# A change to a kernel

A Trainium2 kernel in raw Bass. Each change is traced through the code before it is run; then its result is given, and at the end why.

## The inputs

From the reference program:

~~~python
D_MODEL = 2048
BATCH = 1
SEQ = 256
DEPTH = 1
MLA_HEADS = 8
MLA_Q_RANK = 512
MLA_KV_RANK = 256
MLA_NOPE_DIM = 128
MLA_ROPE_DIM = 64
MLA_V_DIM = 128
MLA_QK_DIM = MLA_NOPE_DIM + MLA_ROPE_DIM
MLA_Q_BLOCK = 128
MOBA_HEADS = 8
MOBA_HEAD_DIM = 128
MOBA_BLOCK = 256
MOBA_TOPK = 3
MOBA_Q_CHUNK = 32
MLA_WIDTH = MLA_HEADS * MLA_V_DIM
MOBA_WIDTH = MOBA_HEADS * MOBA_HEAD_DIM
MIX_WIDTH = MLA_WIDTH + MOBA_WIDTH
IN_SPLITS = (MLA_Q_RANK, MLA_KV_RANK, MLA_ROPE_DIM, MOBA_WIDTH, MOBA_WIDTH, MOBA_WIDTH)
IN_PROJ_DIM = sum(IN_SPLITS)
FFN_DIM = 5632
ROPE_THETA = 10000.0
NORM_EPS = 1e-6
NEG_INF = -1e30
kernel_name = "hymba_mla_moba_macaron_block"
_drawn_inputs = setup_inputs
def setup_inputs(seed: int = 0) -> dict:
    key = jax.random.key(seed)
    ks = jax.random.split(key, 24)
    def w(k, fan_in, fan_out):
        return jax.random.normal(k, (DEPTH, fan_in, fan_out), jnp.float32) * fan_in ** -0.5
    def g(k, n):
        return 1.0 + 0.02 * jax.random.normal(k, (DEPTH, n), jnp.float32)
    return {
        "x": jax.random.normal(ks[0], (BATCH, SEQ, D_MODEL), jnp.float32),
        "ffn1_pre_g": g(ks[1], D_MODEL),
        "ffn1_w_gate": w(ks[2], D_MODEL, FFN_DIM),
        "ffn1_w_up": w(ks[3], D_MODEL, FFN_DIM),
        "ffn1_w_down": w(ks[4], FFN_DIM, D_MODEL),
        "ffn1_post_g": g(ks[5], D_MODEL),
        "mix_pre_g": g(ks[6], D_MODEL),
        "w_in": w(ks[7], D_MODEL, IN_PROJ_DIM),
        "mla_q_norm_g": g(ks[8], MLA_Q_RANK),
        "mla_kv_norm_g": g(ks[9], MLA_KV_RANK),
        "mla_w_uq": w(ks[10], MLA_Q_RANK, MLA_HEADS * MLA_QK_DIM),
        "mla_w_ukv": w(ks[11], MLA_KV_RANK, MLA_HEADS * (MLA_NOPE_DIM + MLA_V_DIM)),
        "mla_out_g": g(ks[12], MLA_WIDTH),
        "moba_out_g": g(ks[13], MOBA_WIDTH),
        "w_out": w(ks[14], MIX_WIDTH, D_MODEL),
        "mix_post_g": g(ks[15], D_MODEL),
        "ffn2_pre_g": g(ks[16], D_MODEL),
        "ffn2_w_gate": w(ks[17], D_MODEL, FFN_DIM),
        "ffn2_w_up": w(ks[18], D_MODEL, FFN_DIM),
        "ffn2_w_down": w(ks[19], FFN_DIM, D_MODEL),
        "ffn2_post_g": g(ks[20], D_MODEL),
    }
def setup_inputs(seed=0):
    import zlib
    import numpy as np
    out = dict(_drawn_inputs(seed))
    spreads = {}
    factors = {'ffn1_pre_g': 3.056,
     'ffn1_post_g': 4.423,
     'mla_q_norm_g': 6.387,
     'mla_kv_norm_g': 4.056,
     'mla_out_g': 22.667,
     'moba_out_g': 21.73,
     'mix_post_g': 10.629,
     'ffn2_pre_g': 19.875,
     'ffn2_post_g': 35.069}
    for name, (base, spread) in spreads.items():
        noise = np.random.default_rng([zlib.crc32(name.encode()), seed]).standard_normal(out[name].shape)
        drawn = base * np.exp(spread * noise) if base else spread * noise
        out[name] = __import__('jax').numpy.asarray(drawn.astype(out[name].dtype))
    for name, factor in factors.items():
        out[name] = (out[name] * factor).astype(out[name].dtype)
    return out
~~~

## The kernel

This version passes the check below. Parts that the changes do not touch are left out, as marked.

~~~python
from collections import namedtuple
from contextlib import ExitStack
import numpy as np
import concourse.bass as bass
from concourse import mybir
P = 128
TILES = 2
TOKENS = P * TILES
D = 2048
DC = D // P
FFN = 5632
FB = 256
# ... lines 13 to 15 left out
HD = 128
ROPE = 64
Q_RANK, KV_RANK = 512, 256
QC, KVC = Q_RANK // P, KV_RANK // P
# ... lines 20 to 26 stand in the diff
UNITS = (N_FB - DENSE) // 2
PAIRS, D_PAIRS = 5, 3
W_CHUNKS, D_CHUNKS = 2 * PAIRS, 2 * D_PAIRS
PLAIN_CHUNKS = (DC - W_CHUNKS) // 2
OPERAND, D_OPERAND, PLAIN_WIDTH = PAIRS * BANK, D_PAIRS * BANK, PLAIN_CHUNKS * BANK
# ... lines 32 to 38 left out
GU1 = 0
DOWN1 = GU1 + 4 * N_FB
DP = 32
IN = DOWN1 + DP
# ... lines 43 to 47 left out
PIECES = DOWN2 + DP
# ... lines 49 to 65 left out
G_ROWS = 4 * DC + QC + KVC
# ... lines 67 to 78 left out
def piece(first, i=0, step=0):
    return Piece(first + step * i, first % RAW, fills_before(first) + (step // RAW) * i, first % 2)
# ... lines 81 to 106 left out
D_GROUPS = 4
# ... lines 108 to 110 left out
SIDE_A11, SIDE_SUMS, SIDE_REST = range(3)
QUAD_AT = {R22: 0, R11: 1, R21: 2, R12: 3}
# ... lines 113 to 119 stand in the diff
            return stack.enter_context(nc.sbuf_tensor(name, shape, dt))
        def sem(name):
            return ctx.enter_context(nc.semaphore(name))
        sb("align_pad", [P, ALIGN_PAD // 4])
        with ExitStack() as s:
            normed = sb("normed", [P, PAIRS, 4, P], F32, s)
            normed_sum = sb("normed_sum", [P, PAIRS, 4, P], F32, s)
# ... lines 127 to 136 left out
        with ExitStack() as s:
            act_hi = sb("act_hi", [P, DC, TOKENS], F32R, s)
            act_lo = sb("act_lo", [P, DC, TOKENS], F32R, s)
        with ExitStack() as s:
            side_hi = sb("side_hi", [P, D_CHUNKS, TOKENS], F32R, s)
            side_lo = sb("side_lo", [P, D_CHUNKS, TOKENS], F32R, s)
# ... lines 143 to 187 left out
        with ExitStack() as s:
            xT = sb("xT", [P, DC, TOKENS], F32, s)
# ... lines 190 to 203 left out
        turn_in = sb("turn_in", [P, TILES, BANK])
# ... lines 205 to 207 left out
        gain_row = sb("gain_row", [P, D])
# ... lines 209 to 225 left out
        gain = sb("gain", [P, G_ROWS])
        rs = sb("rs", [P, 10, TILES])
        minus_half = sb("minus_half", [P, TILES])
# ... lines 229 to 240 stand in the diff
        raw_landed = [sem(f"raw_landed{s}") for s in range(RAW)]
        stored = sem("stored")
# ... lines 243 to 247 left out
        mix_hi_half = sem("mix_hi_half")
        mix_lo_half = sem("mix_lo_half")
# ... lines 250 to 264 left out
        tab_scaled = sem("tab_scaled")
        rot_step = sem("rot_step")
# ... lines 267 to 273 stand in the diff
        down_half_lo = sem("down_half_lo")
        chunk_lo_ready = sem("chunk_lo_ready")
# ... lines 276 to 289 left out
        norm_step = sem("norm_step")
# ... lines 291 to 331 left out
        def turn_at(turn, k, j):
            bank = ((0, 6, 4, 6) if turn == 2 else (6, 6, 4, 6))[k] + j // 2
            return banks[:, bank, (j % 2) * TOKENS:(j % 2 + 1) * TOKENS]
# ... lines 335 to 350 left out
        def raw_of(pc):
            return first_raw[:, :] if isinstance(pc.index, int) and pc.index == IN else raw[:, pc.slot, :]
        def made_at(index):
            if not isinstance(index, int):
                return index + 1
            return {IN - 2: IN, IN - 1: IN + 1, IN: IN - 1}.get(index, index + 1)
        def cut_row(t, chunks, width):
            return t[:, 0:chunks * width].rearrange("p (c n) -> p c n", c=chunks)
        def split_free(pc):
            free = {IN + 2: IN - 1, IN + 3: IN, GU2 - 1: OUT + 3, GU2: GU2 - 2, GU2 + 1: OUT + 3, GU2 + 2: GU2 - 1,
                    GU2 + 3: GU2 + 1}
            return free.get(pc.index, pc.index - 1) if isinstance(pc.index, int) else pc.index - 1
        def act_count(turn, k, j, t=None):
            first = {0: 0, 1: DC, 2: DC + 24, 3: 2 * DC + 24}[turn]
# ... lines 365 to 369 left out
        def quads_turned(turn, k, t=None):
            first = {1: 0, 2: 6, 3: 10}[turn]
            if turn == 2:
                return first + k + 1
            return first + (2 * t + k + 1 if k < 2 else 4 + k - 1)
# ... lines 375 to 381 stand in the diff
            at = DOWN_QUAD_AT[q] * D_OPERAND
            return raw[:, :, :].rearrange("p s n -> p (s n)")[:, at:at + D_OPERAND]\
# ... lines 384 to 392 left out
        def pair_act(op, a):
            if op == O_P1:
                return a11_hi[:, a, :], a11_lo[:, a, :]
            if op in (O_P2, O_P4):
                t = 0 if op == O_P2 else 1
                return act_hi[:, 2 * a + 1, tile_of(t)], act_lo[:, 2 * a + 1, tile_of(t)]
# ... lines 399 to 488 left out
        def _(sp):
            def raw_free(pc):
                if not (isinstance(pc.index, int) and pc.index < RAW):
                    sp.wait_ge(lo_ready, pc.index - RAW + 1)
            def load(pc, width=PIECE):
                raw_free(pc)
                sp.dma_start(raw[:, pc.slot, 0:width], stream[bass.ds(pc.index, 1), :, 0:width]
                             .rearrange("o p n -> (o p) n")).then_inc(raw_landed[pc.slot], 16)
# ... lines 497 to 510 left out
            def load_ahead(stage, n):
                sp.dma_start(ahead[:, n, :], stream[stage + 4 * (DENSE - 1) + n, :, :]).then_inc(ahead_landed[n], 16)
# ... lines 513 to 535 left out
            def load_units(stage):
                load_ahead(stage, 0)
                load_plain(stage, FIRST, L_D)
                sp.wait_ge(rs_ready, rs_of(R_PRE1 if stage == GU1 else R_PRE2))
# ... lines 540 to 570 left out
            def load_down(stage, n):
                pc = down_piece_of(stage, n)
                sp.dma_start(raw[:, pc.slot, :], stream[pc.index, :, :]).then_inc(plain_landed[pc.split], 16)
# ... lines 574 to 580 left out
            def load_down_stage(stage, gain_row_use):
# ... lines 582 to 586 left out
                for n in range(1, D_STEPS):
# ... lines 588 to 591 left out
                    elif n == 24 and stage == DOWN1:
                        sp.wait_ge(hid_lo_ready, 20)
                        sp.dma_start(first_raw[:, :], stream[IN, :, :])\
                          .then_inc(raw_landed[piece(IN).slot], 16)
                    elif n == 12 and stage == DOWN1:
                        sp.dma_start(tab[:, :, :], rope.rearrange("(t p) n -> p t n", p=P)).then_inc(tab_landed, 16)
# ... lines 598 to 619 left out
            def load_mix_first():
                sp.wait_ge(down_lo_ready, D_STEPS)
                for n in range(1, RAW):
# ... lines 623 to 625 left out
                    sp.dma_start(raw[:, pc.slot, :], stream[pc.index, :, :]).then_inc(raw_landed[pc.slot], 16)
            def load_row_late(n, stage):
                sp.wait_ge(piece_used, stage)
                sp.dma_start(gain_row[:, :], post_gains[n, :].partition_broadcast(P)).then_inc(gain_row_landed, 16)
            def load_gain_row(n, uses):
                sp.wait_ge(y_scaled, uses)
                sp.dma_start(gain_row[:, :], post_gains[n, :].partition_broadcast(P)).then_inc(gain_row_landed, 16)
            def load_tokens(first, end, landed):
                sp.dma_start(xT[:, first:end, :], xT_in[:, first:end, :]).then_inc(landed, 16)
# ... lines 635 to 650 stand in the diff
            load(piece(RAW))
            for t in range(TILES):
# ... lines 653 to 655 left out
            load_units(GU1)
# ... lines 657 to 677 left out
        def _(pool):
# ... lines 679 to 691 left out
            def step(ins):
                ins.then_inc(var_ready, 1)
# ... lines 694 to 747 left out
        def _(act):
            def take_high(pc, width=PIECE):
                act.wait_ge(raw_landed[pc.slot], 16 * (pc.fills + 1))
                if isinstance(pc.index, int) and pc.index == IN:
                    act.wait_ge(hid_lo_ready, 24)
                elif isinstance(pc.index, int) and pc.index == IN + 1:
                    act.wait_ge(side_ready, 3 * D_GROUPS)
                elif not (isinstance(pc.index, int) and pc.index < 2):
                    act.wait_ge(piece_used, split_free(pc))
                nc.scalar.activation(split_of(pc)[0][:, 0:width], raw_of(pc)[:, 0:width], ACT.Copy)\
                  .then_inc(hi_ready, 1)
# ... lines 759 to 764 stand in the diff
                    act.wait_ge(quad_turned, quads_turned(turn, k))
                for j in chunks:
                    c = 4 * k + j
                    nc.scalar.activation(act_split(turn, c)[0], turned_chunk(turn, c), ACT.Copy,
                                         scale=gain[:, DC * turn + c:DC * turn + c + 1]).then_inc(act_hi_ready, 1)
            def turn_high_tile(turn, t, k):
                act.wait_ge(quad_turned, quads_turned(turn, k, t))
                for j in range(4):
                    c = 4 * k + j
                    nc.scalar.activation(act_hi[:, c, tile_of(t)], turned_tile(k, j), ACT.Copy,
                                         scale=gain[:, DC * turn + c:DC * turn + c + 1]).then_inc(act_hi_ready, 1)
            def border_high(first, turn, square_tile):
# ... lines 777 to 780 left out
                take_high(piece(first + 2))
# ... lines 782 to 784 left out
                take_high(piece(first + 3))
# ... lines 786 to 914 left out
            def keep_hidden(stage, b):
                first = T_GU1 if stage == GU1 else T_GU2
# ... lines 917 to 919 left out
            def high_part(n, first, end, done):
                pc = piece(n)
                cols = slice(first * BANK, end * BANK)
                nc.scalar.activation(w_hi[:, pc.split, cols], raw[:, n, cols], ACT.Copy).then_inc(done, 1)
            def gate_up(stage, turn):
# ... lines 925 to 931 stand in the diff
                    turn_high(turn, 0, (1,))
# ... lines 933 to 951 stand in the diff
                    act.wait_ge(raw_landed[2], 16)
                    high_part(2, 2, 4, hi_ready)
                    turn_high(turn, 3)
                    act.wait_ge(raw_landed[3], 16)
# ... lines 956 to 958 left out
                    take_high(piece(stage + 4))
                for t in range(TILES):
                    if turn == 0:
                        act.wait_ge(rows_landed[t], 16)
# ... lines 963 to 969 stand in the diff
                take_high(piece(stage + 7))
                keep_hidden(stage, 0)
                take_high(piece(stage + 8))
                act.wait_ge(norm_step, 5 * ffn(stage) + 5)
                nc.scalar.copy(pair_hi[:, :, :, :], normed_sum[:, :, :, :]).then_inc(pair_hi_ready, 1)
                take_high(piece(stage + 9))
                gate(stage, 1, 1)
                nc.scalar.copy(a11_hi[:, :, :], normed[:, :, A11, :]).then_inc(pair_hi_ready, 1)
                take_high(piece(stage + 10))
                operand_high(stage, FIRST, O_P3)
                take_high(piece(stage + 11))
# ... lines 981 to 994 left out
            def take_high_down(pc):
                act.wait_ge(plain_landed[pc.split], 16 * (pc.fills + 1))
                act.wait_ge(piece_used, pc.index - 1)
                nc.scalar.activation(w_hi[:, pc.split, :], raw[:, pc.slot, :], ACT.Copy).then_inc(hi_ready, 1)
            def take_high_halves(pc):
                act.wait_ge(plain_landed[pc.split], 16 * (pc.fills + 1))
                act.wait_ge(piece_used, pc.index - 1)
# ... lines 1002 to 1005 left out
            def hid_high_down(pc, n):
                if n:
                    act.wait_ge(piece_used, pc.index - 1)
# ... lines 1009 to 1021 left out
            def side_high(stage, group, k):
# ... lines 1023 to 1027 left out
                if k == SIDE_SUMS:
                    act.wait_ge(side_summed, 3 * (D_GROUPS * down(stage) + group) + 3)
                    ins = nc.scalar.copy(sums_hi[:, :, :, :], side_sums(group)[:, :, :, :])
                else:
                    ins = nc.scalar.copy(side_of(side_hi, k), hid_side(group, k))
                ins.then_inc(side_hi_ready, 1)
# ... lines 1034 to 1045 left out
            def take_high_last(pc):
                act.wait_ge(piece_used, pc.index - 1)
# ... lines 1048 to 1101 left out
            def keep_qk(j):
                act.wait_ge(turned, T_QK + 1 + j)
                for t in range(TILES):
                    ins = nc.scalar.copy(qkT[:, bass.ds(4 * j, 4), tile_of(t)],
                                         banks[:, 4 + t, :].rearrange("p (h n) -> p h n", h=4))
                ins.then_inc(kept, 1)
            def latent_high(first, chunks, bank, g):
                for c in range(chunks):
                    nc.scalar.activation(lat_hi[:, first + c, :],
                                         banks[:, bank + c // 2, (c % 2) * TOKENS:(c % 2 + 1) * TOKENS],
                                         ACT.Copy, scale=gain[:, g + c:g + c + 1]).then_inc(lat_hi_ready, 1)
# ... lines 1113 to 1116 left out
            def keep_q2(j):
                act.wait_ge(turned, T_UQ + j + 1)
                for t in range(TILES):
                    b = banks[:, 4 + t, :].rearrange("p (h n) -> p h n", h=4)
                    nc.scalar.copy(q2T[:, 2 * j:2 * j + 2, tile_of(t)], b[:, 0:2, :])
                    ins = nc.scalar.copy(q2pT[:, j, tile_of(t)], b[:, 2, :])
                ins.then_inc(kept, 1)
            def keep_k2(j):
                act.wait_ge(turned, T_UKV + j + 1)
                for t in range(TILES):
                    b = banks[:, 4 + t, :].rearrange("p (h n) -> p h n", h=4)
                    ins = nc.scalar.copy(k2T[:, 2 * j:2 * j + 2, tile_of(t)], b[:, 0:2, :])
                ins.then_inc(kept, 1)
# ... lines 1130 to 1155 left out
            def take_high_half(pc, half, first_half=None):
                cols = slice(half * PIECE // 2, (half + 1) * PIECE // 2)
                if half == 0:
                    act.wait_ge(raw_landed[pc.slot], 16 * (pc.fills + 1))
                    act.wait_ge(piece_used, pc.index - 1)
                ins = nc.scalar.activation(w_hi[:, pc.split, cols], raw[:, pc.slot, cols], ACT.Copy)
                if half == 1:
                    ins.then_inc(hi_ready, 1)
                elif first_half is not None:
                    ins.then_inc(first_half, 1)
# ... lines 1166 to 1228 left out
            def mix_out():
                take_high(piece(OUT + 2))
                turn_high(2, 2)
                take_high(piece(OUT + 3))
                turn_high(2, 3)
                for n in range(1, OUT_BLOCKS):
                    take_high(piece(OUT + 4 * n))
                    take_high(piece(OUT + 4 * n + 1))
                    for t in range(TILES):
# ... lines 1238 to 1244 stand in the diff
            border_high(IN, 1, lambda t: square_down(DOWN1, 1, t))
            mix_in()
# ... lines 1247 to 1249 left out
            take_high(piece(GU2))
            take_high(piece(GU2 + 1))
# ... lines 1252 to 1257 left out
        def _(dve):
            def take_low(pc, width=PIECE):
                dve.wait_ge(hi_ready, made_at(pc.index))
                if isinstance(pc.index, int) and pc.index == IN:
                    dve.wait_ge(hid_lo_ready, 28)
                elif isinstance(pc.index, int) and pc.index == IN + 1:
                    dve.wait_ge(down_used, D_STEPS)
                hi, lo = split_of(pc)
                nc.vector.tensor_tensor(lo[:, 0:width], raw_of(pc)[:, 0:width], hi[:, 0:width], ALU.subtract)\
                  .then_inc(lo_ready, 1)
# ... lines 1268 to 1275 left out
            def turn_low(turn, k, chunks=range(4)):
                for j in chunks:
# ... lines 1278 to 1282 left out
                    nc.vector.scalar_tensor_tensor(
                        out=act_split(turn, c)[1], in0=turned_chunk(turn, c),
                        scalar=gain[:, DC * turn + c:DC * turn + c + 1], in1=act_split(turn, c)[0], op0=ALU.mult, op1=ALU.subtract).then_inc(act_ready, 1)
            def multiply_hidden(stage, b, bank):
                turns, job, before = (T_GU1, R_PRE1, 0) if stage == GU1 else (T_GU2, R_PRE2, N_FB)
                if not (isinstance(b, int) and b == 0):
                    dve.wait_ge(turned, b + turns)
                for t in range(TILES):
                    dve.wait_ge(silu_ready, b * 2 + (2 * before + t + 1))
                    nc.vector.scalar_tensor_tensor(
                        out=hid[:, t, :], in0=banks[:, bank + t, FB:], scalar=rs[:, job, t:t + 1],
                        in1=silu[:, t, :], op0=ALU.mult, op1=ALU.mult).then_inc(taken, 1)
# ... lines 1295 to 1311 left out
            def sum2(stage, v):
                dve.wait_ge(sum3_landed, per_unit(stage, v.u, 16, 16))
                nc.vector.tensor_tensor(quad_raw(R11), quad_raw(R11), quad_raw(R22), ALU.add).then_inc(sum_ready, 1)
            def sum4(stage, v):
                dve.wait_ge(sum_ready, per_unit(stage, v.u, 2, 1))
                nc.vector.tensor_tensor(quad_raw(R21), quad_raw(R21), quad_raw(R11), ALU.add).then_inc(sum_ready, 1)
# ... lines 1318 to 1350 left out
            def unit(stage, v, last=False):
# ... lines 1352 to 1364 left out
                multiply_hidden(stage, far_block(before), FAR_BANK)
# ... lines 1366 to 1371 left out
            def spread_rs(stage):
                job = R_PRE1 if stage == GU1 else R_PRE2
                for t in range(TILES):
                    ins = nc.vector.tensor_scalar(rs_rows[:, t, :], ident[:, :], 0.0, rs[:, job, t:t + 1],
                                                  ALU.mult, ALU.add)
                ins.then_inc(rs_spread, 1)
                nc.vector.reciprocal(inv[:, 0, :], rs[:, job, :]).then_inc(inv_ready, 1)
                dve.wait_ge(inv_ready, 2 * ffn(stage) + 1)
# ... lines 1380 to 1397 stand in the diff
                return normed_sum[:, :, n, :]
            def sum_pairs(stage):
                dve.wait_ge(norm_step, 5 * ffn(stage) + 2)
# ... lines 1401 to 1404 left out
                nc.vector.tensor_tensor(sum_at(S4), at(A21), at(A22), ALU.subtract).then_inc(norm_step, 1)
            def sum_pairs_on(stage):
                dve.wait_ge(norm_step, 5 * ffn(stage) + 3)
                nc.vector.tensor_tensor(sum_at(S2), sum_at(S4), at(A11), ALU.subtract).then_inc(norm_step, 1)
                dve.wait_ge(norm_step, 5 * ffn(stage) + 4)
                nc.vector.tensor_tensor(sum_at(S4), at(A12), sum_at(S2), ALU.add).then_inc(norm_step, 1)
# ... lines 1411 to 1414 left out
            def split_a11(stage):
                dve.wait_ge(pair_hi_ready, 2 * ffn(stage) + 2)
                nc.vector.tensor_tensor(a11_lo[:, :, :], normed[:, :, A11, :], a11_hi[:, :, :], ALU.subtract)\
                  .then_inc(pair_ready, 1)
            def add_residual(job, turn, scale_tile, following):
                def add(k, t):
# ... lines 1421 to 1424 left out
                    nc.vector.scalar_tensor_tensor(
                        out=rows[:, t, quarter(k)], in0=scaled[:, t, quarter(k)], scalar=rs[:, job, t:t + 1],
                        in1=rows[:, t, quarter(k)], op0=ALU.mult, op1=ALU.add).then_inc(rows_ready, 1)
# ... lines 1428 to 1472 left out
            def finish():
                def add_part(t, n):
# ... lines 1475 to 1477 left out
                    nc.vector.tensor_scalar(var[:, R_POST2, t:t + 1], sumsq[:, t, 1 + n:2 + n], 4.0 / D,
                                            var[:, R_POST2, t:t + 1], ALU.mult, ALU.add).then_inc(last_var_ready, 1)
                    nc.vector.tensor_tensor(scaled[:, t, quarter(2 + n)], banks[:, down_banks(1, t) + n, :],
                                            gain_row[:, quarter(2 + n)], ALU.mult).then_inc(y_scaled, 1)
                def add_half(t, k):
                    cols = slice(k * D // 2, (k + 1) * D // 2)
                    nc.vector.scalar_tensor_tensor(
                        out=rows[:, t, cols], in0=scaled[:, t, cols], scalar=rs[:, R_POST2, t:t + 1],
                        in1=rows[:, t, cols], op0=ALU.mult, op1=ALU.add).then_inc(rows_ready, 1)
# ... lines 1487 to 1495 left out
            def gate_up(stage):
                if stage == GU2:
                    join_split(stage)
                take_low(piece(stage + 4))
                if stage == GU1:
# ... lines 1501 to 1510 stand in the diff
                take_low(piece(stage + 8))
                split_sums(stage)
                take_low(piece(stage + 9))
                multiply_hidden(stage, 1, 2)
# ... lines 1515 to 1521 left out
                multiply_hidden(stage, 2, 0)
# ... lines 1523 to 1530 left out
                multiply_hidden(stage, near_block(LAST), near_bank(LAST))
                plain_low(stage, TAIL, L_C)
            def take_low_down(pc):
                dve.wait_ge(hi_ready, made_at(pc.index))
# ... lines 1535 to 1541 left out
            def take_low_halves(stage, n):
                pc, splits = down_piece_of(stage, n), half_splits(stage, n)
                for j in range(2):
                    cols = slice(j * D // 2, (j + 1) * D // 2)
                    if j:
                        dve.wait_ge(hi_ready, made_at(pc.index))
# ... lines 1548 to 1589 left out
            def side_low(stage, group, k):
                dve.wait_ge(side_hi_ready, side(stage, group, k))
                if k == SIDE_SUMS:
                    ins = nc.vector.tensor_tensor(sums_lo[:, :, :, :], side_sums(group)[:, :, :, :],
                                                  sums_hi[:, :, :, :], ALU.subtract)
                else:
                    ins = nc.vector.tensor_tensor(side_of(side_lo, k), hid_side(group, k), side_of(side_hi, k),
                                                  ALU.subtract)
                ins.then_inc(side_ready, 1)
# ... lines 1599 to 1603 left out
            def end_add(bank, k):
                nc.vector.tensor_tensor(banks[:, bank, :], banks[:, bank, :], end_part(k), ALU.add).then_inc(end_added, 1)
# ... lines 1606 to 1628 left out
            def scale_down(half, sums_before, t):
# ... lines 1630 to 1634 left out
                nc.vector.tensor_tensor(scaled[:, t, cols], banks[:, b:b + 2, :].rearrange("p b n -> p (b n)"),
                                        gain_row[:, cols], ALU.mult).then_inc(y_scaled, 1)
# ... lines 1637 to 1750 left out
            def mix_in():
# ... lines 1752 to 1764 left out
                for t in range(TILES):
# ... lines 1766 to 1774 left out
                    nc.vector.tensor_tensor(again, a, b, ALU.add).then_inc(pe_rows, 1)
# ... lines 1776 to 1841 left out
            def mask_scores(u):
# ... lines 1843 to 1848 left out
                nc.vector.tensor_tensor_reduce(
                    out=masked[:, a, 0:P], in0=s[:, 0:P], in1=mask[:, P:], scale=1.0, scalar=3 * MASKED,
                    op0=ALU.add, op1=ALU.max, accum_out=peak[:, a, 0:1])
                nc.vector.tensor_tensor_reduce(
                    out=masked[:, a, P:], in0=s[:, P:3 * P], in1=mask[:, :], scale=1.0, scalar=3 * MASKED,
                    op0=ALU.add, op1=ALU.max, accum_out=peak[:, a, 1:2]).then_inc(peaked, 1)
# ... lines 1855 to 1862 left out
            def divide_head(u):
# ... lines 1864 to 1867 left out
                for t in range(TILES):
                    ins = nc.vector.tensor_scalar(heads[:, t, at:at + HD], banks[:, 4 + a, tile_of(t)],
                                                  rtotal[:, a, t:t + 1], None, ALU.mult)
                ins.then_inc(head_out, 1)
# ... lines 1872 to 1878 stand in the diff
                                              w_hi[:, pc.split, cols], ALU.subtract)
                if half == 1:
                    ins.then_inc(lo_ready, 1)
                elif first_half is not None:
                    ins.then_inc(first_half, 1)
# ... lines 1884 to 1888 left out
            def attention():
                for u in range(2, 2 * HEADS + 3):
# ... lines 1891 to 1896 left out
                    if u in (HEADS + 2, HEADS + 3):
                        take_low_half(piece(OUT), u - HEADS - 2)
                    if u in (HEADS + 6, 2 * HEADS + 1):
                        take_low_half(piece(OUT + 1), u // (2 * HEADS))
# ... lines 1901 to 1926 left out
            def scale_out(n, t):
                dve.wait_ge(squared, 16 + 2 * n + t + 1)
                nc.vector.tensor_tensor(scaled[:, t, quarter(n)], result(n, t), gain_row[:, quarter(n)],
                                        ALU.mult).then_inc(y_scaled, 1)
            def low_part(n, first, end, done):
                pc = piece(n)
# ... lines 1933 to 1938 stand in the diff
            turn_low(0, 0, (1,))
            dve.wait_ge(chunk_hi_ready, 2)
# ... lines 1941 to 1978 left out
        def _(pe):
# ... lines 1980 to 1983 left out
            def turn(n_turn, k):
# ... lines 1985 to 1991 left out
                for t in range(TILES):
                    pe.wait_ge(rows_ready, 8 * (n_turn - 1) + 2 * k + t + 1)
                    for j in range(4):
                        c = 4 * k + j
                        mm = nc.tensor.transpose(turn_at(n_turn, k, j)[:, tile_of(t)],
# ... lines 1997 to 2006 left out
            def wait_part(n, j, part_ready, piece_ready):
# ... lines 2008 to 2012 left out
                    pe.wait_ge(part_ready, n + 4)
                elif j == (3, 2, 2, 2)[n]:
# ... lines 2015 to 2023 stand in the diff
                    pe.wait_ge(taken, blk * 2 - 2)
                rhs_hi, rhs_lo = (cut_row(w, 4, width) for w in split_of(pc))
                for j in range(4):
# ... lines 2027 to 2029 left out
                    if halves and j == 2:
                        pe.wait_ge(lo_ready, pc.index + 1)
                    if n_turn is not None:
                        pe.wait_ge(act_ready, act_count(n_turn, i, j))
                    if early is not None:
                        wait_part(early, j, chunk_hi_ready, hi_ready)
                        for t in range(TILES):
                            for lhs in (act_hi, act_lo):
                                nc.tensor.matmul(result(parity, t), lhs[:, c, tile_of(t)], rhs_hi[:, j, :],
                                                 start=c == 0 and lhs is act_hi, stop=False)
                        wait_part(early, j, chunk_lo_ready, lo_ready)
                        for t in range(TILES):
                            mm = nc.tensor.matmul(result(parity, t), act_hi[:, c, tile_of(t)], rhs_lo[:, j, :],
                                                  start=False, stop=c == DC - 1)
                        continue
                    for t in range(TILES):
                        mm = three_passes(result(parity, t)[:, 0:width], act_hi[:, c, tile_of(t)],
# ... lines 2047 to 2092 left out
            def ahead_product(stage, n):
                pe.wait_ge(lo_ready, made(stage, FIRST, B_0 + n))
                if n == 0:
                    pe.wait_ge(taken, 2 * (B_GU1 if stage == GU1 else B_GU2) + 2 * DENSE - 4)
# ... lines 2097 to 2196 left out
            def down_piece(stage, n, taken_before=None):
# ... lines 2198 to 2202 left out
                else:
                    pe.wait_ge(lo_ready, pc.index + 1)
                rhs_hi, rhs_lo = cut(w_hi, pc.split, 2, D // 2), cut(w_lo, pc.split, 2, D // 2)
                for t in range(TILES):
# ... lines 2207 to 2213 left out
                    for j in range(2):
                        if j and half_splits(stage, n):
                            pe.wait_ge(lo_ready, pc.index + 1)
# ... lines 2217 to 2224 left out
            def down_product(gu_stage, stage, n):
# ... lines 2226 to 2232 left out
                if fresh and not half and op == O_P6:
                    pe.wait_ge(kept, (K_GU1 if gu_stage == GU1 else K_GU2) + N_FB)
# ... lines 2235 to 2281 left out
            def last_pieces(before, last):
# ... lines 2283 to 2291 left out
                pe.wait_ge(lo_ready, before.index + 1)
# ... lines 2293 to 2350 left out
            def latent_block(pc, blk, first, chunks, rhs, width):
                pe.wait_ge(lo_ready, pc.index + 1)
# ... lines 2353 to 2450 left out
            def out_piece(pc, i, n, n_turn=None):
                pe.wait_ge(lo_ready, pc.index + 1)
# ... lines 2453 to 2466 left out
            def out_border():
                n = OUT_BLOCKS - 1
                before, last = piece(GU2 - 2), piece(GU2 - 1)
                pe.wait_ge(lo_ready, before.index + 1)
                for j in range(4):
                    out_chunk(before, 2, n, j, 0)
                pe.wait_ge(lo_ready, last.index + 1)
# ... lines 2474 to 2519 left out
    return np.concatenate(parts, axis=1).astype(np.float32)
def lay_out_weights(w):
    stream = np.zeros((PIECES, P, PIECE), np.float32)
    paired = np.zeros((8 * UNITS + 8 * D_GROUPS, P, OPERAND), np.float32)
    def put(first, a):
        groups, cols, chunks, _, width = a.shape
# ... lines 2526 to 2530 left out
    for n, gu, dn in ((1, GU1, DOWN1), (2, GU2, DOWN2)):
# ... lines 2532 to 2538 left out
        for half in range(2):
# ... lines 2540 to 2547 left out
        for u in range(1, UNITS + 1):
            near, far = blocks[DENSE + 2 * (u - 1)], blocks[DENSE + 2 * (u - 1) + 1]
            row, mid = gu + 4 * DENSE + PLAIN * (u - 1), W_CHUNKS + PLAIN_CHUNKS
            stream[row:row + PLAIN, :, 0:PLAIN_WIDTH] = [side_by_side(b[c:c + PLAIN_CHUNKS])
                                                         for b in (near, far) for c in (W_CHUNKS, mid)]
            row = 4 * ((n - 1) * UNITS + u - 1)
            paired[row:row + 4] = [side_by_side([b[2 * a + k] for a in range(PAIRS)])
# ... lines 2555 to 2563 left out
    put(OUT, cut_up(np.concatenate([w_out[D // 2:], w_out[:D // 2]]), 4, BANK))
    return stream, paired
def kernel(**inputs):
    import concourse.bacc as bacc
    from concourse.bass_utils import run_bass_kernel_spmd
    w = {name: np.asarray(a) for name, a in inputs.items()}
    x = np.ascontiguousarray(w["x"])
# ... lines 2571 to 2582 stand in the diff
    nc = bacc.Bacc("TRN2", target_bir_lowering=False, num_devices=1, dynamic_dma_scratch_size=SCRATCH)
    args = [nc.dram_tensor(f"in_{n}", a.shape, F32, kind="ExternalInput").ap() for n, a in arrays.items()]
    args.append(nc.dram_tensor("out_rows", (1, TOKENS, D), F32, kind="ExternalOutput").ap())
    build_layer(nc, *args)
    ins = {f"in_{n}": a for n, a in arrays.items()}
    return run_bass_kernel_spmd(nc, [ins], core_ids=[0]).results[0]["out_rows"]
~~~

## The check

Each version is built for the chip and then run in the instruction-level simulator with its race detector on. The run must end, and the outputs must be finite and agree with the reference within bounds. A version can fail by a data race, a semaphore race, a deadlock, NaN or inf, wrong values, a read of memory that it has not written, or a refusal by the build. The simulator fills memory that was never written with NaN and refuses most reads of bytes that still belong to an earlier tile.

## Change 1, to the kernel above

~~~diff
--- before.py
+++ after.py
@@ -20,7 +20,7 @@
 BANK = 512
 RAW = 4
 PIECE = 2048
-WARM = 14
+WARM = 13
 SCRATCH = 1024
 ALIGN_PAD = 896
 DENSE = 4
@@ -113,7 +113,7 @@
 DOWN_QUAD_AT = {R22: 0, R11: 1, R21: 2, R12: 3}
 OP_RAW = {O_P1: R11, O_P3: R22, O_P7: R22, O_P6: R11, O_P5: R12, O_P2: R21, O_P4: R21}
 DOWN_RAW = {O_P1: R11, O_P3: R22, O_P7: R22, O_P6: R11, O_P5: R12, O_P2: R21, O_P4: R21}
-def build_layer(nc, x, xT_in, stream, paired, gains, post_gains, rope, out):
+def build_layer(nc, x, xT_in, stream, paired, head_in, post_gains, rope, out):
     ctx = ExitStack()
     with ctx:
         def sb(name, shape, dt=F32, stack=ctx):
@@ -229,12 +229,13 @@
         inv = sb("inv", [P, 2, TILES])
         first_root = sb("first_root", [P, 1])
         kept3 = raw[:, RAW, PLAIN_WIDTH:]
+        head_rows = turn_in[:, :, :].rearrange("p t n -> p (t n)")[:, 0:G_ROWS + 2 * TOKENS]
+        head_tokens = head_rows[:, G_ROWS:].rearrange("p (c n) -> p c n", c=2)
         rs_rows = raw[:, RAW, PLAIN_WIDTH:PLAIN_WIDTH + TOKENS].rearrange("p (t n) -> p t n", t=TILES)
         junk_mix = probs[:, 0, 0:256].bitcast(BF16)
         banks = ctx.enter_context(nc.psum_tensor("banks", [P, 8, BANK], F32))
         xT_landed = [sem(f"xT_landed{k}") for k in range(4)]
         rows_landed = [sem(f"rows_landed{t}") for t in range(TILES)]
-        gains_landed = sem("gains_landed")
         tab_landed = sem("tab_landed")
         rows_spilled = sem("rows_spilled")
         gain_row_landed = sem("gain_row_landed")
@@ -267,7 +268,9 @@
         pe_rows = sem("pe_rows")
         lat_hi_ready = sem("lat_hi_ready")
         lat_ready = sem("lat_ready")
-        first_landed = [sem(f"first_landed{n}") for n in range(4)]
+        first_landed = [sem(f"first_landed{n}") for n in range(5)]
+        half_landed = sem("half_landed")
+        gains_kept = sem("gains_kept")
         tokens_landed = sem("tokens_landed")
         chunk_hi_ready = sem("chunk_hi_ready")
         down_half_hi = sem("down_half_hi")
@@ -375,7 +378,9 @@
         def turned_tile(k, j):
             return banks[:, 6 + k, tile_of(j)]
         def turned_chunk(turn, c):
-            return xT[:, c, :] if turn == 0 else turn_at(turn, c // 4, c % 4)
+            if turn == 0:
+                return head_tokens[:, c, :] if c < 2 else xT[:, c, :]
+            return turn_at(turn, c // 4, c % 4)
         def quad_raw(q):
             return quads[:, QUAD_AT[q], :]
         def down_quad(q):
@@ -635,16 +640,18 @@
             def load_part(n, first, end, landed):
                 sp.dma_start(raw[:, n, first * BANK:end * BANK], stream[n, :, first * BANK:end * BANK])\
                   .then_inc(landed, 16)
-            load_tokens(0, 2, tokens_landed)
+            sp.dma_start(head_rows, head_in).then_inc(tokens_landed, 16)
             load_part(0, 0, 1, first_landed[0])
             load_part(0, 1, 2, first_landed[1])
             load_tokens(2, 4, xT_landed[0])
-            load_part(0, 2, 4, raw_landed[0])
-            load_tokens(4, 8, xT_landed[1])
-            load_part(1, 0, 2, first_landed[2])
+            load_part(0, 2, 3, first_landed[2])
+            load_part(0, 3, 4, raw_landed[0])
+            load_tokens(4, 6, half_landed)
+            load_part(1, 0, 2, first_landed[3])
+            load_tokens(6, 8, xT_landed[1])
             load_part(1, 2, 4, raw_landed[1])
             load_tokens(8, 12, xT_landed[2])
-            load_part(2, 0, 2, first_landed[3])
+            load_part(2, 0, 2, first_landed[4])
             load_part(2, 2, 4, raw_landed[2])
             load_tokens(12, 16, xT_landed[3])
             load(piece(3))
@@ -759,6 +766,8 @@
             def turn_high(turn, k, chunks=range(4)):
                 if turn == 0 and k == 0 and chunks[0] < 2:
                     act.wait_ge(tokens_landed, 16)
+                elif turn == 0 and k == 1 and chunks[0] < 2:
+                    act.wait_ge(half_landed, 16)
                 elif turn == 0:
                     act.wait_ge(xT_landed[k], 16)
                 else:
@@ -925,7 +934,7 @@
                 if turn == 0:
                     act.wait_ge(mask_cleared, 1)
                     nc.scalar.copy(junk[:, 0:1], mask[:, 0:1])
-                    act.wait_ge(gains_landed, 16)
+                    act.wait_ge(gains_kept, 1)
                     turn_high(turn, 0, (0,))
                     act.wait_ge(first_landed[0], 16)
                     high_part(0, 0, 1, chunk_hi_ready)
@@ -933,19 +942,20 @@
                     act.wait_ge(first_landed[1], 16)
                     high_part(0, 1, 2, chunk_hi_ready)
                     turn_high(turn, 0, (2,))
-                    act.wait_ge(raw_landed[0], 16)
+                    act.wait_ge(first_landed[2], 16)
                     high_part(0, 2, 3, chunk_hi_ready)
                     turn_high(turn, 0, (3,))
+                    act.wait_ge(raw_landed[0], 16)
                     high_part(0, 3, 4, hi_ready)
                     turn_high(turn, 1, (0, 1))
-                    act.wait_ge(first_landed[2], 16)
+                    act.wait_ge(first_landed[3], 16)
                     high_part(1, 0, 1, chunk_hi_ready)
                     high_part(1, 1, 2, chunk_hi_ready)
                     turn_high(turn, 1, (2, 3))
                     act.wait_ge(raw_landed[1], 16)
                     high_part(1, 2, 4, hi_ready)
                     turn_high(turn, 2, (0, 1))
-                    act.wait_ge(first_landed[3], 16)
+                    act.wait_ge(first_landed[4], 16)
                     act.wait_ge(piece_used, split_free(piece(2)))
                     high_part(2, 0, 2, chunk_hi_ready)
                     turn_high(turn, 2, (2, 3))
@@ -963,7 +973,11 @@
                     square(rows[:, t, :], junk[:, :], t, 0)
                     if turn and t == 0:
                         take_high(piece(stage + 4))
-                take_high(piece(stage + 5))
+                if turn == 0:
+                    for half in range(2):
+                        take_high_half(piece(stage + 5), half, mix_hi_half)
+                else:
+                    take_high(piece(stage + 5))
                 act.wait_ge(rs_ready, rs_of(R_PRE1 if stage == GU1 else R_PRE2))
                 gate(stage, 0, 0)
                 take_high(piece(stage + 6))
@@ -1238,7 +1252,6 @@
                         square_out(n - 1, t)
                     take_high(piece(OUT + 4 * n + 2))
                     take_high(piece(OUT + 4 * n + 3))
-            act.dma_start(gain[:, :], gains).then_inc(gains_landed, 16)
             gate_up(GU1, 0)
             down_proj(GU1, DOWN1)
             take_high(piece(IN + 1))
@@ -1380,18 +1393,22 @@
                 nc.vector.tensor_scalar(inv[:, 1, :], inv[:, 0, :], -1.0, None, ALU.mult).then_inc(inv_ready, 1)
             def join_split(stage):
                 dve.wait_ge(act_ready, act_count(0 if stage == GU1 else 3, (W_CHUNKS - 1) // 4, (W_CHUNKS - 1) % 4))
-                nc.vector.tensor_tensor(normed[:, :, :, :].rearrange("p a o n -> p (a o n)"),
-                                        act_hi[:, 0:W_CHUNKS, :].rearrange("p c n -> p (c n)"),
-                                        act_lo[:, 0:W_CHUNKS, :].rearrange("p c n -> p (c n)"), ALU.add)\
-                  .then_inc(norm_step, 1)
-            def norm_pairs(stage):
+                flat = normed[:, :, :, :].rearrange("p a o n -> p (a o n)")
+                cuts = (0, W_CHUNKS // 2, W_CHUNKS) if stage == GU1 else (0, W_CHUNKS)
+                for first, end in zip(cuts, cuts[1:]):
+                    ins = nc.vector.tensor_tensor(flat[:, first * TOKENS:end * TOKENS],
+                                                  act_hi[:, first:end, :].rearrange("p c n -> p (c n)"),
+                                                  act_lo[:, first:end, :].rearrange("p c n -> p (c n)"), ALU.add)
+                ins.then_inc(norm_step, 1)
+            def norm_pairs(stage, pairs):
                 dve.wait_ge(rs_turned, ffn(stage) + 1)
                 dve.wait_ge(norm_step, 5 * ffn(stage) + 1)
-                for a in range(PAIRS):
+                for a in pairs:
                     both = normed[:, a, :, :].rearrange("p (k t) n -> p k (t n)", k=2)
                     row = banks[:, X_BANK, 0:TOKENS].unsqueeze(1).to_broadcast([P, 2, TOKENS])
                     ins = nc.vector.tensor_tensor(both, both, row, ALU.mult)
-                ins.then_inc(norm_step, 1)
+                if a == PAIRS - 1:
+                    ins.then_inc(norm_step, 1)
             def at(op):
                 return normed[:, :, op, :]
             def sum_at(n):
@@ -1501,10 +1518,18 @@
                     join_split(stage)
                 dve.wait_ge(rs_ready, rs_of(R_PRE1 if stage == GU1 else R_PRE2))
                 spread_rs(stage)
-                take_low(piece(stage + 5))
-                multiply_hidden(stage, 0, 0)
-                norm_pairs(stage)
-                take_low(piece(stage + 6))
+                if stage == GU1:
+                    for half in range(2):
+                        take_low_half(piece(stage + 5), half, mix_lo_half)
+                    multiply_hidden(stage, 0, 0)
+                    norm_pairs(stage, range(2))
+                    take_low(piece(stage + 6))
+                    norm_pairs(stage, range(2, PAIRS))
+                else:
+                    take_low(piece(stage + 5))
+                    multiply_hidden(stage, 0, 0)
+                    norm_pairs(stage, range(PAIRS))
+                    take_low(piece(stage + 6))
                 sum_pairs(stage)
                 take_low(piece(stage + 7))
                 sum_pairs_on(stage)
@@ -1872,7 +1897,7 @@
             def take_low_half(pc, half, first_half=None):
                 cols = slice(half * PIECE // 2, (half + 1) * PIECE // 2)
                 if half == 0 and first_half is not None:
-                    dve.wait_ge(mix_hi_half, 1)
+                    dve.wait_ge(mix_hi_half, 1 if pc.index == GU1 + 5 else 2)
                 else:
                     dve.wait_ge(hi_ready, pc.index + 1)
                 ins = nc.vector.tensor_tensor(w_lo[:, pc.split, cols], raw[:, pc.slot, cols],
@@ -1933,6 +1958,8 @@
                 cols = slice(first * BANK, end * BANK)
                 nc.vector.tensor_tensor(w_lo[:, pc.split, cols], raw[:, n, cols], w_hi[:, pc.split, cols],
                                         ALU.subtract).then_inc(done, 1)
+            dve.wait_ge(tokens_landed, 16)
+            nc.vector.tensor_copy(gain[:, :], head_rows[:, 0:G_ROWS]).then_inc(gains_kept, 1)
             turn_low(0, 0, (0,))
             dve.wait_ge(chunk_hi_ready, 1)
             low_part(0, 0, 1, chunk_lo_ready)
@@ -2015,9 +2042,9 @@
                     pe.wait_ge(piece_ready, n + 1)
             def dense_piece(pc, i, blk, parity, width=BANK, n_turn=None, middle=None):
                 early = pc.index if isinstance(pc.index, int) and pc.index < 4 else None
-                halves = isinstance(pc.index, int) and pc.index == IN + 8
+                halves = isinstance(pc.index, int) and pc.index in (GU1 + 5, IN + 8)
                 if halves:
-                    pe.wait_ge(mix_lo_half, 1)
+                    pe.wait_ge(mix_lo_half, 1 if pc.index == GU1 + 5 else 2)
                 elif early is None:
                     pe.wait_ge(lo_ready, pc.index + 1)
                 if i == 0 and not (isinstance(blk, int) and blk in (B_GU1, B_GU1 + 1)):
@@ -2571,12 +2598,14 @@
     gains = [w[n][0] for n in ("ffn1_pre_g", "mix_pre_g", "moba_out_g", "mla_out_g", "ffn2_pre_g",
                                "mla_q_norm_g", "mla_kv_norm_g")]
     stream, paired = lay_out_weights(w)
+    x_turned = np.ascontiguousarray(x[0].reshape(TOKENS, DC, P).transpose(2, 1, 0))
     arrays = {
         "x": x,
-        "x_turned": np.ascontiguousarray(x[0].reshape(TOKENS, DC, P).transpose(2, 1, 0)),
+        "x_turned": x_turned,
         "weights": stream,
         "paired": paired,
-        "gains": np.ascontiguousarray(np.concatenate(gains).reshape(G_ROWS, P).T),
+        "head": np.concatenate([np.concatenate(gains).reshape(G_ROWS, P).T, x_turned[:, 0:2, :].reshape(P, 2 * TOKENS)],
+                               axis=1),
         "post_gains": np.concatenate([w["ffn1_post_g"], w["mix_post_g"], w["ffn2_post_g"]]),
         "rope": rope_tables(),
     }
~~~

### Trace

1. Hunks in order.
   - `WARM` goes from 14 to 13.
   - The parameter `gains` becomes `head_in`.
   - `head_rows` and `head_tokens` become views of `turn_in`. `gains_landed` goes away.
   - `first_landed` grows to 5. `half_landed` and `gains_kept` are new.
   - `turned_chunk` for turn 0 takes chunks 0 and 1 from `head_tokens`.
   - The SP start-up loads are recut.
   - `turn_high` gets a `half_landed` branch.
   - ACT `gate_up` waits move, and piece 5 is taken in halves. The ACT gains DMA is removed.
   - `join_split` is cut in two for GU1. `norm_pairs` takes a range, and DVE `gate_up` reorders around it.
   - `take_low_half` and `dense_piece` get counts 1 or 2 on `mix_hi_half` and `mix_lo_half`.
   - DVE copies `gain`. The host array `head` replaces `gains`.

2. Shape of the head. `G_ROWS = 4 * DC + QC + KVC` = 64 + 4 + 2 = 70. The view is 70 + 2*256 = 582 columns. `turn_in` is `[P, TILES, BANK]` = 1024 floats per partition, so the view fits. The host concatenates [128,70] with `x_turned[:, 0:2, :].reshape(P, 2 * TOKENS)` = [128,512], giving [128,582]. The order of `arrays` is x, x_turned, weights, paired, head, post_gains, rope, which is the parameter order of `build_layer`. `head_tokens` starts at byte 280, a multiple of 4. The operand rule for fp32 holds.

3. Who writes `gain` before its readers? DVE runs `dve.wait_ge(tokens_landed, 16)` and then `tensor_copy(gain..., head_rows[:, 0:G_ROWS]).then_inc(gains_kept, 1)`. ACT runs `act.wait_ge(gains_kept, 1)` before `turn_high(turn, 0, (0,))`. DVE itself reads `gain` as a pointer scalar in `turn_low`, and the Trainium skill's Vector page warns that a same-engine read-after-write is not safe without a semaphore. Does anything sit between? `turn_low` takes `in1=act_split(turn, c)[0]`, which ACT writes only after `gains_kept`. Its wait is in the left-out lines 1278 to 1282, but it must already cover ACT's high part, and the chain copy → `gains_kept` → ACT → `act_hi_ready` → DVE then orders the scalar. It holds if that wait is on `act_hi_ready`.

4. Is the start a cycle? The copy needs only SP's first DMA. ACT needs `mask_cleared` and `gains_kept`. DVE's `turn_low` follows ACT. There is no loop.

5. Token chunks, each with its load.
   - Chunks 0 and 1: head, `tokens_landed`; `chunks[0] < 2` at k=0 waits it.
   - Chunks 2 and 3: `load_tokens(2, 4, xT_landed[0])`; `(2,)` and `(3,)` fall to `xT_landed[0]`.
   - Chunks 4 and 5: `half_landed`; k=1, `(0, 1)` takes the new branch.
   - Chunks 6 and 7: `load_tokens(6, 8, xT_landed[1])`; `(2, 3)` waits `xT_landed[1]`.
   - Chunks 8 to 15 are unchanged.

   `xT[:, 0:2]` is now never written. The printed reader is `turned_chunk`, which now avoids it. Whether another line reads those columns is left out.

6. Weight parts. Piece 0 has banks 0, 1 and 2 on `first_landed[0..2]` and bank 3 on `raw_landed[0]`. ACT waits `first_landed[2]` before `high_part(0, 2, 3)` and `raw_landed[0]` before `high_part(0, 3, 4)`. Piece 1's first half is on `first_landed[3]`, piece 2's on `first_landed[4]`, and both waits were renumbered. Each semaphore gets one DMA of 16 here. `raw_landed[0]` next rises with piece 4, behind `lo_ready`. No DMA pair shares an in-flight count. `chunk_hi_ready` still goes 1, 2, 3, then 4, 5, then 6, so `wait_part`'s `n + 4` is undisturbed.

7. Piece 5 on ACT. `take_high_half(piece(5), 0, mix_hi_half)` waits `raw_landed[1]` at 16*(fills+1) and `piece_used` at 4. The old `take_high` waited the same, because `split_free` gives 5-1 = 4. Half 0 increments `mix_hi_half` to 1 and half 1 increments `hi_ready` to 6. The function is defined at line 1156, and `gate_up` is called only after that, so the name resolves.

8. Piece 5 on DVE and PE. Half 0 waits `mix_hi_half` 1, writes `w_lo` columns 0 to 1023 and raises `mix_lo_half` to 1. Half 1 waits `hi_ready` 6 and raises `lo_ready` to 6. Is `w_lo` split 1 still read by PE for piece 3? The `mix_hi_half` increment lies behind ACT's `piece_used` 4, so that read is over. PE's `dense_piece` waits `mix_lo_half` 1. With width 512, j = 0 and 1 read columns 0 to 1023, and at j = 2 it waits `lo_ready` 6. Raw slot 1 is reloaded with piece 9 behind `lo_ready` 6, after both halves.

9. Piece IN+8. The waits become 2. The second increment of `mix_hi_half` needs `piece_used` at IN+7, which PE reaches long after passing piece 5. So neither a wait for 1 nor one for 2 can be met by the wrong increment. In `take_low_half` the OUT pieces pass `first_half` None and keep `hi_ready`. Other users of these two semaphores could only be in left-out lines.

10. `join_split`. `normed` has 5*4*128 = 2560 columns and `W_CHUNKS` * 256 = 2560. The cuts are (0, 5, 10), so the columns are 0:1280 and 1280:2560. Only the second instruction increments `norm_step`. The VectorE queue is strict FIFO and a held instruction aside, completion of the later one is what readers see. A doubt arises over the first half: its bytes (pairs 0, 1 and half of 2) are read by `norm_pairs`, well behind in the same queue, after the semaphore of the instruction following it. The skill lists one intervening DVE op as enough to remove the stale read.

11. `norm_pairs` on GU1. `range(2)` gives a = 0, 1 with a final a of 1, not 4: no increment. `range(2, 5)` ends at a = 4 and increments once. `norm_step` goes 1 then 2, and `sum_pairs` waits 2. GU2 uses `range(5)`, one increment. The counts of 5 per stage stay.

12. `X_BANK` lifetime. Pairs 2 to 4 are now multiplied after `take_low(piece(stage + 6))`, so PE may run piece 6 while DVE reads `banks[:, X_BANK, 0:TOKENS]`. Does piece 6 or a step just behind it write that bank? Block 1's result sits at banks 2 and 3 per `multiply_hidden(stage, 1, 2)`, and block 0's at 0 and 1. The turn of hidden block 0, released by `taken`, might come after piece 6. Its bank and the value of `X_BANK` are left out. If they were equal, PE's write would race with this read, since `lo_ready` 7 no longer implies `norm_step` 2. Piece 7's `lo_ready` does still lie behind `norm_pairs`. The printed lines show no overlap.

13. `turn_in` reuse. The last readers of the head are `turn_low` and `turn_high` of chunk 1, at the very start. The name suggests its usual writers belong to the mix stage, behind many waits; those lines are left out. `head_rows` is written by SP with no wait as the first DMA, so an earlier writer would clash, and none is printed.

14. Remaining. `WARM` 13 shortens a warm-up. Net two more semaphores against the 256 on the core, of which some are reserved, is small. SBUF does not grow. Removing the ACT DMA takes `gains_landed` with it, and its only printed wait became `gains_kept`.

15. Forecast. The counts, slices and landings agree throughout. The riskiest new access is the late read of `X_BANK` in step 12, for which the printed banks 0 to 3 of the dense blocks show no conflict. For the new `gain` copy, the closing line is `act.wait_ge(gains_kept, 1)`. The version is expected to pass, with the remaining doubt on unseen bank numbers and on `turn_in`.

Verdict before the run: it passes the check (chance of passing: 82 in 100).

### Result

The version failed with a data race.

~~~text
RaceCondition: Single-core race (core 0)
WRITE(xT) without proper synchronization with prior op READ(turn_in) which is DVE instruction #1, but this WRITE is only synchronized with DVE instructions through #0. The current op is SDMA packets on HWDGE queue of SP (qSPDynamicHW) engines 0,1,2,3,4,5,6,7,8,9,10,11,12,13,14,15 (#8 on engine 0).
Prior Instruction I-3368 : DVE TensorCopy wait:S[tokens_landed]>=16 out=[dt.float32@gain_set:[[70, 128], [1, 70]]] in=[dt.float32@turn_in_set:[[1024, 128], [1, 70]]]  update:S[gains_kept]++1
Current Instruction I-60 :  SP DMACopy out=[dt.float32@xT_set+1536:[[4096, 128], [1, 512]]] in=[dt.float32@in_x_turned_set+1536:[[4096, 128], [1, 512]]] queue=qSPDynamicHW mode=Copy oob_is_err=True cce_op=AluOpType.bypass single_packet=False ant_dge_precooked=True  update:S[xT_landed1]+=16
~~~

## Trying a fix

The message sets a write of `xT` from element 1536, chunk 6, so `load_tokens(6, 8, xT_landed[1])`, against DVE #1, the copy of 70 `turn_in` columns into `gain`. `xT` sits in the inner stack `s`; `turn_in` is allocated later in `ctx`, so it likely reuses the bytes that `s` gave back. SP issues that load with no wait on DVE. The line that set it off is `head_rows = turn_in[...]`. The head needs 582 columns clear of every token load until its copy and chunks 0 and 1 are read. `raw[:, RAW, ...]` has 2048 columns. Likely its first load follows `load(piece(RAW))`, whose `lo_ready` 1 comes after those reads. Two free chunks of `xT` give only 512 columns, and splitting the head undoes its one DMA.

~~~diff
--- before.py
+++ after.py
@@ -230,5 +230,5 @@
         first_root = sb("first_root", [P, 1])
         kept3 = raw[:, RAW, PLAIN_WIDTH:]
-        head_rows = turn_in[:, :, :].rearrange("p t n -> p (t n)")[:, 0:G_ROWS + 2 * TOKENS]
+        head_rows = raw[:, RAW, 0:G_ROWS + 2 * TOKENS]
         head_tokens = head_rows[:, G_ROWS:].rearrange("p (c n) -> p c n", c=2)
         rs_rows = raw[:, RAW, PLAIN_WIDTH:PLAIN_WIDTH + TOKENS].rearrange("p (t n) -> p t n", t=TILES)
~~~

The head leaves the bytes shared with `xT`, and pieces 0 to 3 land in other slots. A load into slot `RAW` issued after `load(piece(RAW))` follows `lo_ready` 1, hence the `gain` copy and both engines' reads of chunks 0 and 1. No count or space total changes. The risks are a left-out early user of that slot, and the late `X_BANK` read, which the first race could have hidden. Passing is more likely than not. Chance of passing: 77 in 100.

The patched version passed the check.

The pass confirms that the head's clash with the token loads is gone. It was not run on a chip. The patch cures the fault by separating the bytes, adds no wait and keeps the single head DMA. It ties up slot `RAW` at start-up. That no left-out line used the slot earlier was a guess, which the run did not contradict. Holding the clashing token loads behind the head's last readers would also order the accesses; it was not tried.

## Why change 1 failed

Before the change, chunks 0 and 1 landed in `xT` itself and the gains straight in `gain`, so none of the data that the head now holds sat in `turn_in`.

On a chip the results could be wrong (not run). The rule, from the Trainium skill's page "Trainium Architecture — The Big Picture", is that the engines run in parallel and synchronize only through semaphores. Tokens could replace gains before they are copied, and the two DMA writes to the shared bytes have no wait between them either.

The trace in hindsight. Step 13 went wrong. It asked about "`turn_in` reuse", said "The name suggests its usual writers belong to the mix stage", and looked only for writers under the name `turn_in`. It assumed that a separate name means separate bytes. Step 2 was right about size, argument order and alignment, but did not ask which other tensor holds those bytes. Step 15 was wrong that the landings agree throughout and wrong to rank the `X_BANK` read as the riskiest new access; it left `turn_in` as a remaining doubt.

The printed code gave the warning: `xT = sb("xT", [P, DC, TOKENS], F32, s)` belongs to a closed scope, while `turn_in = sb("turn_in", [P, TILES, BANK])` follows at the outer level. The printed start-up loads up to `load_tokens(12, 16, xT_landed[3])` contain no wait on `gains_kept`. The precise offset was not printed, but the exposure was.

Step 5 treated chunks 0 and 1 as safely moved without asking whether later token loads land on the moved copy. The doubt in step 12 about `X_BANK` applies to the patched version too, which has the same order and shows no race.

To carry over. When a change parks early data in a buffer that used to be filled late, check which scoped tensors were released before that buffer was allocated, and whether any of them is written or still read while the parked data is live, with nothing that orders those accesses against the parked data's writes and reads.
